# A change to a kernel

A Trainium2 kernel in Tile for eight cores. Each change is traced through the code before it is run; then its result is given, and at the end why.

## The inputs

From the reference program:

~~~python
D_MODEL = 2048
BATCH = 1
SEQ = 256
DEPTH = 1
N_META = 16
LEAD = 128
N_PAD = LEAD - N_META
MIX_WIDTH = D_MODEL
ATTN_HEADS = 8
ATTN_QK_DIM = 64
ATTN_V_DIM = 2 * ATTN_QK_DIM
ATTN_WIDTH = ATTN_HEADS * ATTN_V_DIM
DN_HEADS = 8
DN_DK = 128
DN_DV = 128
DN_WIDTH = DN_HEADS * DN_DV
CONV_K = 4
CHUNK = 64
Q_BLOCK = 128
FFN_HIDDEN = -(-8 * D_MODEL // (3 * 256)) * 256
EPS = 1e-6
NEG = -1e30
A_Q = ATTN_HEADS * 2 * ATTN_QK_DIM
A_K = ATTN_HEADS * 2 * ATTN_QK_DIM
A_V = ATTN_WIDTH
D_Q = DN_HEADS * DN_DK
D_K = DN_HEADS * DN_DK
D_V = DN_WIDTH
D_Z = DN_WIDTH
D_B = DN_HEADS
D_A = DN_HEADS
COL_SIZES = (A_Q, A_K, A_V, D_Q, D_K, D_V, D_Z, D_B, D_A)
SPLITS = tuple(int(s) for s in np.cumsum(COL_SIZES)[:-1])
IN_COLS = int(sum(COL_SIZES))
CONV_CH = D_Q + D_K + D_V
kernel_name = "hymba_diffattn_gdn_alibi_meta"
_drawn_inputs = setup_float32
def setup_float32(seed: int = 0) -> dict:
    key = jax.random.key(0)
    ks = jax.random.split(key, 20)
    f32 = jnp.float32
    def normal(k, shape, scale):
        return jax.random.normal(k, shape, f32) * scale
    def gain(k, shape):
        return 1.0 + 0.02 * jax.random.normal(k, shape, f32)
    dt = jnp.exp(jax.random.uniform(ks[13], (DEPTH, DN_HEADS), f32,
                                    math.log(1e-3), math.log(1e-1)))
    return {
        "x": normal(ks[0], (BATCH, SEQ, D_MODEL), 1.0),
        "meta_tokens": normal(ks[1], (N_META, D_MODEL), 1.0),
        "attn_norm_w": gain(ks[2], (DEPTH, D_MODEL)),
        "w_in": normal(ks[3], (DEPTH, D_MODEL, IN_COLS), D_MODEL ** -0.5),
        "q_norm_w": gain(ks[4], (DEPTH, ATTN_QK_DIM)),
        "k_norm_w": gain(ks[5], (DEPTH, ATTN_QK_DIM)),
        "lambda_q1": normal(ks[6], (DEPTH, ATTN_QK_DIM), 0.1),
        "lambda_k1": normal(ks[7], (DEPTH, ATTN_QK_DIM), 0.1),
        "lambda_q2": normal(ks[8], (DEPTH, ATTN_QK_DIM), 0.1),
        "lambda_k2": normal(ks[9], (DEPTH, ATTN_QK_DIM), 0.1),
        "subln_w": gain(ks[10], (DEPTH, ATTN_V_DIM)),
        "conv_w": normal(ks[11], (DEPTH, CONV_CH, CONV_K), CONV_K ** -0.5),
        "a_log": jnp.log(jax.random.uniform(ks[12], (DEPTH, DN_HEADS), f32, 1.0, 16.0)),
        "dt_bias": dt + jnp.log(-jnp.expm1(-dt)),
        "o_norm_w": gain(ks[14], (DEPTH, DN_DV)),
        "w_out": normal(ks[15], (DEPTH, MIX_WIDTH, D_MODEL), MIX_WIDTH ** -0.5),
        "ffn_norm_w": gain(ks[16], (DEPTH, D_MODEL)),
        "w_gate": normal(ks[17], (DEPTH, D_MODEL, FFN_HIDDEN), D_MODEL ** -0.5),
        "w_up": normal(ks[18], (DEPTH, D_MODEL, FFN_HIDDEN), D_MODEL ** -0.5),
        "w_down": normal(ks[19], (DEPTH, FFN_HIDDEN, D_MODEL), FFN_HIDDEN ** -0.5),
    }
def setup_float32(seed=0):
    import zlib
    import numpy as np
    out = dict(_drawn_inputs(seed))
    spreads = {}
    factors = {'q_norm_w': 6.302,
     'k_norm_w': 5.383,
     'lambda_q1': 4.22,
     'lambda_k2': 8.0,
     'subln_w': 4.808,
     'o_norm_w': 7.491,
     'ffn_norm_w': 4.589}
    for name, (base, spread) in spreads.items():
        noise = np.random.default_rng([zlib.crc32(name.encode()), seed]).standard_normal(out[name].shape)
        drawn = base * np.exp(spread * noise) if base else spread * noise
        out[name] = __import__('jax').numpy.asarray(drawn.astype(out[name].dtype))
    for name, factor in factors.items():
        out[name] = (out[name] * factor).astype(out[name].dtype)
    return out
def setup_inputs():
    return {k: jnp.asarray(v).astype(jnp.bfloat16) for k, v in setup_float32(0).items()}
~~~

## The kernel

This version passes the check below. Parts that the changes do not touch are left out, as marked.

~~~python
from contextlib import ExitStack
import numpy as np
import concourse.bass as bass
from concourse import mybir
F = mybir.ActivationFunctionType
OP = mybir.AluOpType
AX = mybir.AxisListType
BF = mybir.dt.bfloat16
F32 = mybir.dt.float32
ALL = ("core_a", "core_b", "hbm")
NM = 16
NT = 272
KT = 16
# ... lines 14 to 18 left out
def _tables():
    import ml_dtypes
    i = np.arange(128)
    ident = np.eye(128)
    tg = (i[:, None] > i[None, :]).astype(np.float32)
    lev = []
    for s in range(1, NLV + 1):
        same = (i[:, None] >> s) == (i[None, :] >> s)
        lo = ((i[:, None] >> (s - 1)) & 1) == 0
# ... lines 28 to 31 left out
    bias = np.zeros((8, 128, 144 + 272))
    for h in range(8):
        sl = 2.0 ** (-(h + 1))
        for c0, q0, nk in ((0, 16, 144), (144, 144, 272)):
# ... lines 36 to 39 left out
    sel = np.zeros((8, 2, 8), np.float32)
    for h in range(8):
        sel[h, :, h] = 1.0
    return cb, bias.astype(ml_dtypes.bfloat16), sel
def kernel(tc, ins, outs):
    nc = tc.nc
    V, S, G, T, SP = nc.vector, nc.scalar, nc.gpsimd, nc.tensor, nc.sync
# ... lines 47 to 50 left out
    out = outs[0]
    with ExitStack() as top:
# ... lines 53 to 59 stand in the diff
            return sb.tile(shape, dt, name=name)
        def ps(tag, dt=F32):
            return pp.tile([128, 512 if dt == F32 else 1024], dt, name="ps_" + tag + "L" + str(__import__("sys")._getframe(1).f_lineno), tag=tag, bufs=NB[tag])
# ... lines 63 to 99 stand in the diff
                    live[j] = n
        S.preload_act_table_set("natural_log_exp_and_others")
        pid = SP.partition_id()
        xT = eb.tile([128, KT, NT], BF, name="xT")
        S.dma_start_transpose(out=xT[:, :, 16:144], in_=ins["x"][0, 0:128, :])
        S.dma_start_transpose(out=xT[:, :, 144:272], in_=ins["x"][0, 128:256, :])
        vt1 = st([16, 128], BF, "vt1")
        G.dma_start(out=vt1[:], in_=ins["attn_norm_w"][0].rearrange("(k p) -> k p", p=128))
        cb = st([128, 2 * 128], BF, "cb")
        G.dma_start(out=cb[:], in_=cb_d[:, 0:256])
        ident, tg = cb[:, 0:128], cb[:, 128:256]
        meta = eb.tile([16, 2048], BF, name="meta")
        G.dma_start(out=meta[:], in_=ins["meta_tokens"][:, :])
# ... lines 113 to 117 left out
        sel = st([128, 2, 8], F32, "sel")
# ... lines 119 to 121 left out
        vt2 = st([8, 128], BF, "vt2")
# ... lines 123 to 126 left out
        G.dma_start(out=hv[:, 0, :], in_=ins["a_log"][0:1, :].to_broadcast([128, 8]))
        G.dma_start(out=hv[:, 1, :], in_=ins["dt_bias"][0:1, :].to_broadcast([128, 8]))
        for r, nm in ((2, "q_norm_w"), (3, "k_norm_w")):
# ... lines 130 to 146 left out
        wdk = load_w(4096, "wdk")
# ... lines 148 to 155 left out
        wk_ = load_w(1024, "wk_")
        wq = load_w(0, "wq")
        bias = st([128, 416], BF, "bias")
        SP.dma_start(out=bias[:], in_=bias_d[bass.ds(pid * 128, 128), :])
        wdv = load_w(5120, "wdv")
        wdq = load_w(3072, "wdq")
        wz = load_w(6144, "wz")
        ones = st([128, 128], BF, "ones")
        V.memset(ones[:], 1.0)
        eps = st([128, 1], F32, "eps")
        V.memset(eps[:], 1e-6)
        lq = st([128, 1], F32, "lq")
        V.memset(lq[:], float(np.log(128.0 ** -0.5)))
# ... lines 169 to 172 left out
        blk = st([128, 128], BF, "blk")
        V.memset(blk[:], 0.0)
        V.memset(blk[0:64, 0:64], 1.0)
        V.memset(blk[64:128, 64:128], 1.0)
        one1 = st([1, 1], F32, "one1")
        V.memset(one1[:], 1.0)
        ones_f = st([128, 128], F32, "ones_f")
        V.memset(ones_f[:], 1.0)
        bat = st([128, 4, 2], F32, "bat")
        bar = st([128, 3, 2, 8], F32, "bar")
        V.memset(bar[:, 0], 0.0)
        xin = {}
        for nm in ("dk", "dv", "dq"):
            xin[nm] = st([128, 3 + NT], BF, "xin_" + nm)
            V.memset(xin[nm][:, 0:3], 0.0)
        p = ps("s")
        for _ in range(40):
            T.matmul(p[:, 0:128], ones[:], ones[:], start=True, stop=True)
        p = ps("s", BF)
        T.transpose(p[:, 0:16], vt1[:], ident[0:16, 0:16])
        vc1 = st([128, 16], F32, "vc1")
        V.tensor_copy(vc1[:], p[:, 0:16])
        p = ps("s", BF)
        for k in range(KT):
            T.transpose(p[:, 16 * k : 16 * k + 16], meta[:, 128 * k : 128 * k + 128], ident[0:16, 0:16])
# ... lines 198 to 216 left out
        xw = eb.tile([128, KT, NT], BF, name="xw")
# ... lines 218 to 222 left out
        le = leo[:, 0:128]
# ... lines 224 to 233 left out
        def silu(e, m):
            S.activation(e, m, F.Exp, scale=-1.0)
            S.activation(e, e, F.Ln, bias=1.0)
            S.activation(e, e, F.Exp, scale=-1.0)
        def rsq(dst, src, scale, bias_ap, lbias=None):
            S.activation(dst, src, F.Ln, bias=bias_ap, scale=scale)
            if lbias is None:
                S.activation(dst, dst, F.Exp, scale=-0.5)
            else:
                S.activation(dst, dst, F.Exp, scale=-0.5, bias=lbias)
# ... lines 244 to 334 stand in the diff
        nbeta = st([128, 3], F32, "nbeta")
        dec0 = st([16, NT], F32, "dec0")
        dec1 = st([128, 256], F32, "dec1")
# ... lines 338 to 367 stand in the diff
                )
                T.matmul(
                    gr[:, 16:NT], ghl[:, 1, e : e + 1].to_broadcast([128, 128]), leo[:], start=False, stop=False
                )
# ... lines 372 to 398 stand in the diff
        u0 = st([16, 4, 16], BF, "u0")
# ... lines 400 to 440 stand in the diff
                V.tensor_tensor(
                    x[:].rearrange("p a b -> p (a b)")[:, lo:],
                    q[0:n, lo : 2 * n],
                    x_[:].rearrange("p a b -> p (a b)")[:, lo:],
                    op=OP.add,
                )
            xts[c] = x[:, 1, :]
        qs = st([128, 256], BF, "qs")
        qn = st([128, 256], BF, "qn")
        vs = st([128, NT], BF, "vs")
        a0 = st([16, 256], BF, "a0")
        a1 = st([128, 256], BF, "a1")
        a2 = st([128, 128], BF, "a2")
        v0 = st([16, 128], BF, "v0")
# ... lines 455 to 483 stand in the diff
        wk2 = st([128, 2], F32, "wk2")
        nlam = st([128, 1], F32, "nlam")
        sub8 = st([128, 1], F32, "sub8")
        vc = st([128, 8], F32, "vc")
        kz = st([128, 2, NT], F32, "kz")
# ... lines 489 to 497 stand in the diff
            lam = st([128, 1], F32, "lam")
            V.tensor_tensor(lam[:], vc[:, 6:7], vc[:, 7:8], op=OP.mult)
# ... lines 500 to 631 stand in the diff
                inverse(us[0], 128, 7, 1),
# ... lines 633 to 641 stand in the diff
        rs_ = [st([128, 8, 2, 128], BF, f"og{h}") for h in range(2)]
        h2a = [st([128, 8, 258], BF, f"h2a{h}") for h in range(2)]
# ... lines 644 to 654 left out
        with tc.collective(replica_groups=[list(range(8))], shared_outs=shared, sems=12) as cc:
            sems = list(cc.sems)
            def bcast(dst, src, pat):
                sm = sems.pop(0)
                n = cc.remote_dma_broadcast_einops(dst[:], src[:], remote_sem=sm, repeat=pat)
                cc.wait_inc(sm, n, acquire=[dst[:]])
            for h in range(2):
                bcast(rs_[h], osend[h], "R p a t -> S p R a t")
            for t in GU0:
                G.tensor_copy(t[:, 8, 0:1], osend[1][:, 1, 0:1])
# ... lines 665 to 671 stand in the diff
                            ph[:, 128 * c : 128 * c + 128],
                            wo[:, 8 * a + r, 128 * c : 128 * c + 128],
# ... lines 674 to 678 left out
                h2f.append(hf)
# ... lines 680 to 713 left out
            for h in range(2):
# ... lines 715 to 718 left out
                r2s.append(r2)
            for ch, (c0, n) in enumerate(CH):
                for h in range(2):
                    r2 = r2s[h]
                    pg, pu = ps("pj"), ps("s")
                    for k in range(KT):
                        l = h2a[h][:, k // 2, 128 * (k % 2) : 128 * (k % 2) + 128]
                        T.matmul(pg[:, 0:n], l, wg[ch][:, k, :], start=(k == 0), stop=(k == KT - 1))
                        T.matmul(pu[:, 0:n], l, wu[ch][:, k, :], start=(k == 0), stop=(k == KT - 1))
                    sg = wk.tile([128, 384], F32, name="sg")
# ... lines 729 to 735 stand in the diff
                        t = st([128, 3, 128], BF, f"tA{h}")
                        V.tensor_copy(t[:].rearrange("p a b -> p (a b)"), q[:, 0:384])
                        bcast(hA[h], t, "R p a t -> S p R a t")
                    else:
                        for j in range(2):
                            T.transpose(q[:, 128 * j : 128 * j + 128], hd[:, 128 * j : 128 * j + 128], ident)
                        T.transpose(q[0:64, 256:384], hd[:, 256:320], ident)
                        t = st([128, 2, 128], BF, f"tB{h}")
                        V.tensor_copy(t[:].rearrange("p a b -> p (a b)"), q[:, 0:256])
                        bcast(hB[h], t, "R p a t -> S p R a t")
                        t = st([64, 128], BF, f"tC{h}")
# ... lines 747 to 753 stand in the diff
                            po[:, 0:256], hA[h][:, r, j, :], wd[:, r, j, :], start=(r == 0 and j == 0), stop=False
                        )
                for r in range(8):
                    for j in range(2):
                        T.matmul(po[:, 0:256], hB[h][:, r, j, :], wd[:, r, 3 + j, :], start=False, stop=False)
                for r in range(8):
                    T.matmul(po[:, 0:256], hC[h][:, r, :], wdl[:, r, :], start=False, stop=(r == 7))
                ft = st([128, 256], BF, f"ft{h}")
                V.tensor_tensor(ft[:], po[:, 0:256], h2t[h][:], op=OP.add)
                bcast(fin[h], ft, "R p f -> S p R f")
# ... lines 764 to 767 left out
~~~

## The check

Each version is built for the chip and then run in the instruction-level simulator with its race detector on. The run must end, and the outputs must be finite and agree with the reference within bounds. A version can fail by a data race, a semaphore race, a deadlock, NaN or inf, wrong values, a read of memory that it has not written, or a refusal by the build. The simulator fills memory that was never written with NaN and refuses most reads of bytes that still belong to an earlier tile. Tile gives a tile its slot at its first write; tiles of one tag take their slots in the order in which the code first writes them, while other ready work may be reordered; a deadlock over slots is found when the kernel is built. The race detector takes semaphore waits and drains, with what follows from them, as order. Queue order serves between TensorE's matmuls and transposes, except in the row-tile case below; on another engine it does not order a compute instruction's write after an earlier compute instruction's read, whatever the distance. It also counts as data races, when nothing orders them, two engines on one PSUM bank and 32-partition quadrant, reads included; two matmuls from different row tiles of one tiling mode into one bank and quadrant; and two Pool instructions in which different Q7 cores both read or both write the same 16 partitions, the cores being counted from each operand's start partition. A wait on an engine's compute instruction covers its earlier compute instructions. Most reads of SBUF or PSUM bytes last written under another tensor's name are refused, padding included.

## Change 1, to the kernel above

~~~diff
--- before.py
+++ after.py
@@ -53,7 +53,7 @@
         sb = top.enter_context(tc.sbuf_pool(name="sb", bufs=1))
         wk = top.enter_context(tc.sbuf_pool(name="wk", bufs=2))
         pp = top.enter_context(tc.psum_pool(name="ps", bufs=1))
-        NB = {"pj": 2, "s": 3, "a": 2, "o": 1}
+        NB = {"pj": 2, "s": 6}
         es = ExitStack()
         eb = es.enter_context(tc.sbuf_pool(name="eb", bufs=1))
         def st(shape, dt, name):
@@ -63,37 +63,35 @@
         def drive(ready, *gens):
             free = {}
             made = dict(ready)
-            live = []
-            def pull(g, t):
+            hop = {"P": 0.2, "V": 0.14, "A": 0.14, "G": 0.14, "": 0.0}
+            banks = NB["s"]
+            def pull(g, t, last):
                 try:
-                    ops, need, sets = next(g)
+                    y = next(g)
                 except StopIteration:
                     return None
-                ops = [(o[0], float(o[1:])) for o in ops.split()]
-                return [g, t, ops, need.split(), sets.split()]
-            def start(s):
-                if any(n not in made for n in s[3]):
-                    return None
-                t = max([s[1]] + [made[n] for n in s[3]]) + 0.08
-                return max(t, free.get(s[2][0][0], 0.0))
-            live = [s for s in (pull(g, 0.0) for g in gens) if s]
+                y = (y, "", "") if isinstance(y, str) else y + ("",) * (3 - len(y))
+                o = y[0].rstrip("+-")
+                return [g, t, o[0], float(o[1:]), y[0][len(o) :], y[1].split(), y[2].split(), last]
+            live = [s for s in (pull(g, 0.0, "") for g in gens) if s]
             while live:
                 best = None
                 for j, s in enumerate(live):
-                    t = start(s)
-                    if t is not None and (best is None or t < best[0] - 1e-9):
+                    if any(n not in made for n in s[5]) or ("+" in s[4] and banks == 0):
+                        continue
+                    t = max([s[1]] + [made[n] for n in s[5]]) + (hop[s[7]] if s[7] != s[2] else 0.06)
+                    t = max(t, free.get(s[2], 0.0))
+                    if best is None or t < best[0] - 1e-9:
                         best = (t, j)
-                assert best is not None, [s[3] for s in live]
+                assert best is not None, [s[5] for s in live]
                 t, j = best
-                s = live[j]
-                last = s[2][0][0]
-                for e, d in s[2]:
-                    t = max(t + (0.08 if e != last else 0.0), free.get(e, 0.0)) + d
-                    free[e] = t
-                    last = e
-                for n in s[4]:
-                    made[n] = t
-                n = pull(s[0], t)
+                g, _, e, d, io, _, sets, _ = live[j]
+                banks += io.count("-") - io.count("+")
+                t += d
+                free[e] = t
+                for n in sets:
+                    made[n] = t + (0.14 if e == "P" else 0.08)
+                n = pull(g, t, e)
                 if n is None:
                     live.pop(j)
                 else:
@@ -244,91 +242,121 @@
         rstd = st([128, NT], F32, "rstd")
         rtok = st([128, 3], F32, "rtok")
         def norm_x():
-            pss = ps("a")
+            for g in range(8):
+                yield "V0.4", "x", f"xw{g}"
+                for j in range(2 * g, 2 * g + 2):
+                    V.tensor_scalar(xw[:, j, :], xT[:, j, :], vc1[:, j : j + 1], None, op0=OP.mult)
+        def sumsq():
+            sqs = [eb.tile([128, 4, NT], BF, name=f"sq{g}") for g in range(2)]
             for g in range(4):
-                yield "V0.8 A1.0", "x", f"xw{g}"
-                for j in range(4 * g, 4 * g + 4):
-                    V.tensor_scalar(xw[:, j, :], xT[:, j, :], vc1[:, j : j + 1], None, op0=OP.mult)
-                sq = wk.tile([128, 4, NT], BF, name="sq")
+                yield "A1.0", "x", ""
+                sq = sqs[g % 2]
                 S.activation(sq[:], xT[:, 4 * g : 4 * g + 4, :], F.Square)
-                yield "P0.6", "", ""
+                if g == 0:
+                    yield "P0.6+"
+                    pss = ps("s")
+                else:
+                    yield "P0.6"
                 for j in range(4):
                     T.matmul(pss[:, 0:NT], ones[:], sq[:, j, :], start=(g + j == 0), stop=(g + j == 6))
-            yield "A0.7", "", "rstd"
+            yield "A0.7-", "", "rstd"
             S.activation(rstd[:], pss[:, 0:NT], F.Ln, bias=eps[:], scale=1.0 / 2048)
             S.activation(rstd[:], rstd[:], F.Exp, scale=-0.5)
-            yield "P0.2 V0.14", "", "rtok"
+            yield "P0.2+"
             p = ps("s")
             for c, (t0, n) in enumerate(TB):
                 T.matmul(p[0:n, c : c + 1], rstd[0:1, t0 : t0 + n], one1[:], start=True, stop=True)
+            yield "V0.14-", "", "rtok"
             V.tensor_copy(rtok[0:16, 0:1], p[0:16, 0:1])
             V.tensor_copy(rtok[:, 1:3], p[:, 1:3])
-        va0 = st([16, 128], BF, "va0")
-        va = st([128, 2, 128], BF, "va")
+        vb = st([128, 3, 144], F32, "vb")
+        va = st([128, 3, 128], BF, "va")
         r_k = st([128, NT], F32, "r_k")
         r_q = st([128, 256], F32, "r_q")
         zr = st([128, 256], F32, "zr")
+        PJ = ("dk", "v", "k", "q", "dv", "dq", "z")
+        PW = {"dk": (wdk, 0), "k": (wk_, 0), "q": (wq, 16), "dv": (wdv, 0), "dq": (wdq, 0), "z": (wz, 16)}
+        pjt = {}
         def projections():
-            for nm in ("dk", "v", "k", "q", "dv", "dq", "z"):
-                q = ps("pj")
+            for i, nm in enumerate(PJ):
+                wait = f"p_{PJ[i - 2]}" if i >= 2 else ""
                 if nm == "v":
                     for c, (t0, n) in enumerate(TB):
                         for g in range(2):
-                            yield "P0.6", f"w_v xw{2 * g + 1}", ""
+                            yield "P0.6", f"w_v xw{4 * g + 3} {wait}", "pp_v" if c + g == 3 else ""
+                            if c + g == 0:
+                                pjt[nm] = ps("pj")
                             for k in range(8 * g, 8 * g + 8):
                                 T.matmul(
-                                    q[0:n, 144 * c : 144 * c + 144],
+                                    pjt[nm][0:n, 144 * c : 144 * c + 144],
                                     xw[:, k, t0 : t0 + n],
                                     wv[:, k, :],
                                     start=(k == 0),
                                     stop=(k == KT - 1),
                                 )
-                    yield "V0.14 A0.25 V0.14 A0.25 V0.14 A0.25", "rtok", "p_v"
+                    continue
+                w, lo = PW[nm]
+                for g in range(8):
+                    yield "P0.28", f"w_{nm} xw{g} {wait}", "pp_" + nm if g == 7 else ""
+                    if g == 0:
+                        pjt[nm] = ps("pj")
+                    for k in range(2 * g, 2 * g + 2):
+                        T.matmul(
+                            pjt[nm][:, 0 : NT - lo], w[:, k, :], xw[:, k, lo:], start=(k == 0), stop=(k == KT - 1)
+                        )
+        def evictions():
+            for nm in PJ:
+                if nm == "v":
                     for c, (t0, n) in enumerate(TB):
-                        s_ = q[0:n, 144 * c : 144 * c + 144]
+                        yield "V0.28", "pp_v rtok", "p_v" if c == 2 else ""
                         V.tensor_scalar(
-                            bar[0:n, c].rearrange("p a b -> p (a b)"),
-                            s_[:, 128:144],
-                            rtok[0:n, c : c + 1],
-                            None,
-                            op0=OP.mult,
-                        )
-                        S.activation(
-                            va0[:] if c == 0 else va[:, c - 1, :], s_[:, 0:128], F.Copy, scale=rtok[0:n, c : c + 1]
+                            vb[0:n, c, :], pjt[nm][0:n, 144 * c : 144 * c + 144], rtok[0:n, c : c + 1], None, op0=OP.mult
                         )
                     continue
-                w, lo = {"dk": (wdk, 0), "k": (wk_, 0), "q": (wq, 16), "dv": (wdv, 0), "dq": (wdq, 0), "z": (wz, 16)}[nm]
-                for g in range(4):
-                    yield "P0.57", f"w_{nm} xw{g}", ""
-                    for k in range(4 * g, 4 * g + 4):
-                        T.matmul(q[:, 0 : NT - lo], w[:, k, :], xw[:, k, lo:], start=(k == 0), stop=(k == KT - 1))
-                yield "V0.36", "rstd", "p_" + nm
+                lo = PW[nm][1]
+                yield "V0.36", f"rstd pp_{nm}", "p_" + nm
                 dst = {"k": r_k, "q": r_q, "z": zr}.get(nm)
                 V.tensor_tensor(
-                    xin[nm][:, 3:] if dst is None else dst[:], q[:, 0 : NT - lo], rstd[:, lo:], op=OP.mult
+                    xin[nm][:, 3:] if dst is None else dst[:], pjt[nm][:, 0 : NT - lo], rstd[:, lo:], op=OP.mult
                 )
+        def silu(e, m):
+            yield "A0.32"
+            S.activation(e, m, F.Exp, scale=-1.0)
+            yield "A0.32"
+            S.activation(e, e, F.Ln, bias=1.0)
+            yield "A0.32"
+            S.activation(e, e, F.Exp, scale=-1.0)
         def dn_conv(o, c, lo, name):
             x_ = xin[name]
             n = NT - lo
-            yield "P0.57 V0.35", "p_" + name, ""
+            yield "P0.57+", "p_" + name
             y = ps("s")
             for j in range(4):
                 T.matmul(y[:, 0:n], dg[:, c, j, :], x_[:, lo + j : lo + j + n], start=(j == 0), stop=(j == 3))
+            yield "V0.35-"
             m = st([128, n], F32, "m_" + name)
             V.tensor_scalar(m[:], y[:, 0:n], -40.0, None, op0=OP.max)
-            yield "A0.96 V0.35", "", ""
-            e = wk.tile([128, NT], F32, name="e_silu")
-            silu(e[:, 0:n], m[:])
-            V.tensor_tensor(o[:], m[:], e[:, 0:n], op=OP.mult)
-        def l2n(o, s_, n, lbias, sets):
-            yield "V0.2 P0.14 A0.7 V0.35", "", sets
-            q = wk.tile([128, NT], BF, name="sq_l2")
-            V.tensor_tensor(q[:, 0:n], s_[:], s_[:], op=OP.mult)
+            e = eb.tile([128, n], F32, name="e_" + name)
+            yield from silu(e[:], m[:])
+            yield "V0.35"
+            V.tensor_tensor(o[:], m[:], e[:], op=OP.mult)
+        def l2n(o, s_, n, lbias, sets, name):
+            yield "V0.2"
+            q = st([128, n], BF, "sq_" + name)
+            V.tensor_tensor(q[:], s_[:], s_[:], op=OP.mult)
+            yield "P0.14+"
             z = ps("s")
-            T.matmul(z[:, 0:n], ones[:], q[:, 0:n], start=True, stop=True)
-            r = wk.tile([128, NT], F32, name="r_l2")
-            rsq(r[:, 0:n], z[:, 0:n], 1.0, eps[:], lbias)
-            V.tensor_tensor(o[:], s_[:], r[:, 0:n], op=OP.mult)
+            T.matmul(z[:, 0:n], ones[:], q[:], start=True, stop=True)
+            yield "A0.37-"
+            r = eb.tile([128, n], F32, name="r_" + name)
+            S.activation(r[:], z[:, 0:n], F.Ln, bias=eps[:])
+            yield "A0.32"
+            if lbias is None:
+                S.activation(r[:], r[:], F.Exp, scale=-0.5)
+            else:
+                S.activation(r[:], r[:], F.Exp, scale=-0.5, bias=lbias)
+            yield "V0.35", "", sets
+            V.tensor_tensor(o[:], s_[:], r[:], op=OP.mult)
         ks = st([128, NT], BF, "ks")
         kn = st([128, NT], BF, "kn")
         beta = st([128, 3], F32, "beta")
@@ -338,30 +366,42 @@
         dec2 = st([128, 128], F32, "dec2")
         def dn_k():
             yield from dn_conv(ks, 1, 0, "dk")
-            yield from l2n(kn, ks, NT, None, "kn")
+            yield from l2n(kn, ks, NT, None, "kn", "dk")
         def decays():
-            yield "V0.5 A0.1", "p_v", ""
+            yield "V0.5", "p_v"
             bam = st([128, 4, 2, 8], F32, "bam")
-            V.tensor_tensor(bam[:, 0:3], bar[:], sel[:, None, :, :].to_broadcast([128, 3, 2, 8]), op=OP.mult)
+            ba_v = vb[:, :, 128:144].rearrange("p c (a h) -> p c a h", a=2)
+            V.tensor_tensor(bam[:, 0:3], ba_v, sel[:, None, :, :].to_broadcast([128, 3, 2, 8]), op=OP.mult)
             V.tensor_tensor(bam[:, 3], hv[:], sel[:], op=OP.mult)
             V.tensor_reduce(bat[:], bam[:], axis=AX.X, op=OP.add)
             V.tensor_scalar(bat[:, 0:3, 1], bat[:, 0:3, 1], bat[:, 3, 1:2], None, op0=OP.add)
+            yield "A0.1"
             nega = st([128, 1], F32, "nega")
             S.activation(nega[:], bat[:, 3, 0:1], F.Exp)
-            yield "V0.2 A0.2 V0.3", "", "gt"
+            yield "V0.2"
             gt = st([128, 3], F32, "gt")
             nab = st([128, 3], F32, "nab")
             V.scalar_tensor_tensor(nab[:], bat[:, 0:3, 1], -1.0, bat[:, 0:3, 1], op0=OP.mult, op1=OP.min)
-            V.tensor_scalar(nega[:], nega[:], -1.0, None, op0=OP.mult)
+            V.tensor_scalar(beta[:], bat[:, 0:3, 0], -40.0, None, op0=OP.max)
+            yield "A0.3"
             S.activation(nab[:], nab[:], F.Exp)
             S.activation(nab[:], nab[:], F.Ln, bias=1.0)
+            S.activation(beta[:], beta[:], F.Exp, scale=-1.0)
+            yield "V0.35"
+            V.tensor_scalar(nega[:], nega[:], -1.0, None, op0=OP.mult)
             V.scalar_tensor_tensor(gt[:], bat[:, 0:3, 1], 0.0, nab[:], op0=OP.max, op1=OP.add)
             V.tensor_scalar(gt[:], gt[:], nega[:], None, op0=OP.mult)
             ghl = st([128, 3, 2], BF, "ghl")
             V.tensor_copy(ghl[:, :, 0], gt[:])
             V.tensor_tensor(ghl[:, :, 1], gt[:], ghl[:, :, 0], op=OP.subtract)
-            yield "P1.1 V0.14 V0.4 V0.4 V0.26 A0.32 A0.2 A0.32", "", "dec"
+            yield "P1.0++"
             gr, gc = ps("s"), ps("s")
+            T.matmul(gc[0:16, 0:2], le[0:16, 0:16], ghl[0:16, 0, :], start=True, stop=True)
+            T.matmul(gc[:, 2:4], ones[0:16, :], ghl[0:16, 0, :], start=True, stop=False)
+            T.matmul(gc[:, 2:4], le, ghl[:, 1, :], start=False, stop=True)
+            T.matmul(gc[:, 4:6], ones[0:16, :], ghl[0:16, 0, :], start=True, stop=False)
+            T.matmul(gc[:, 4:6], ones[:], ghl[:, 1, :], start=False, stop=False)
+            T.matmul(gc[:, 4:6], le, ghl[:, 2, :], start=False, stop=True)
             for e in range(2):
                 T.matmul(
                     gr[:, 0:NT], ghl[0:16, 0, e : e + 1].to_broadcast([16, 128]), leo0[:], start=(e == 0), stop=False
@@ -372,27 +412,21 @@
                 T.matmul(
                     gr[:, 144:NT], ghl[:, 2, e : e + 1].to_broadcast([128, 128]), le, start=False, stop=(e == 1)
                 )
-            T.matmul(gc[0:16, 0:2], le[0:16, 0:16], ghl[0:16, 0, :], start=True, stop=True)
-            T.matmul(gc[:, 2:4], ones[0:16, :], ghl[0:16, 0, :], start=True, stop=False)
-            T.matmul(gc[:, 2:4], le, ghl[:, 1, :], start=False, stop=True)
-            T.matmul(gc[:, 4:6], ones[0:16, :], ghl[0:16, 0, :], start=True, stop=False)
-            T.matmul(gc[:, 4:6], ones[:], ghl[:, 1, :], start=False, stop=False)
-            T.matmul(gc[:, 4:6], le, ghl[:, 2, :], start=False, stop=True)
+            yield "V0.3-", "", "beta"
             ncol = st([128, 3], F32, "ncol")
+            V.tensor_scalar(beta[:], beta[:], 1.0, None, op0=OP.add)
             V.tensor_reduce(ncol[0:16, 0:1], gc[0:16, 0:2], axis=AX.X, op=OP.add, negate=True)
             V.tensor_reduce(
                 ncol[:, 1:3], gc[:, 2:6].rearrange("p (b e) -> p b e", b=2), axis=AX.X, op=OP.add, negate=True
             )
-            for d, n, c, lo in ((dec1, 128, 1, 16), (dec2, 128, 2, 144), (dec0, 16, 0, 0)):
-                V.tensor_scalar(d[:], gr[0:n, lo:NT], ncol[0:n, c : c + 1], 0.0, op0=OP.add, op1=OP.min)
-            for d in (dec1, dec2, dec0):
-                S.activation(d[:], d[:], F.Exp)
-            yield "V0.07 A0.1 V0.25", "", "beta"
-            V.tensor_scalar(beta[:], bat[:, 0:3, 0], -40.0, None, op0=OP.max)
-            S.activation(beta[:], beta[:], F.Exp, scale=-1.0)
-            V.tensor_scalar(beta[:], beta[:], 1.0, None, op0=OP.add)
             V.reciprocal(beta[:], beta[:])
             V.tensor_scalar(nbeta[:], beta[:], -1.0, None, op0=OP.mult)
+            for d, n, c, lo, w in ((dec1, 128, 1, 16, "V0.4"), (dec2, 128, 2, 144, "V0.26"), (dec0, 16, 0, 0, "V0.4-")):
+                yield w
+                V.tensor_scalar(d[:], gr[0:n, lo:NT], ncol[0:n, c : c + 1], 0.0, op0=OP.add, op1=OP.min)
+            for c, d in ((1, dec1), (2, dec2), (0, dec0)):
+                yield "A0.31", "", f"dec{c}"
+                S.activation(d[:], d[:], F.Exp)
         w0 = st([16, NT], BF, "w0")
         w1 = st([128, 256], BF, "w1")
         w2 = st([128, 128], BF, "w2")
@@ -400,41 +434,51 @@
         us = [eb.tile([128, NLV, 128], BF, name=f"u{c}") for c in (1, 2)]
         xts = {}
         def lower():
-            yield "P0.13 V0.93", "kn dec beta", "u1"
-            kk = ps("s")
-            T.matmul(kk[:, 0:256], kn[:, 16:144], kn[:, 16:272], start=True, stop=True)
-            V.scalar_tensor_tensor(w1[:], kk[:, 0:256], nbeta[:, 1:2], dec1[:], op0=OP.mult, op1=OP.mult)
+            yield "P0.13+", "kn"
+            k1 = ps("s")
+            T.matmul(k1[:, 0:256], kn[:, 16:144], kn[:, 16:272], start=True, stop=True)
+            yield "P0.07+"
+            k2 = ps("s")
+            T.matmul(k2[:, 0:128], kn[:, 144:272], kn[:, 144:272], start=True, stop=True)
+            yield "P0.14+"
+            k0 = ps("s")
+            T.matmul(k0[0:16, 0:NT], kn[:, 0:16], kn[:], start=True, stop=True)
+            yield "V0.4-", "dec1 beta"
+            V.scalar_tensor_tensor(w1[:], k1[:, 0:256], nbeta[:, 1:2], dec1[:], op0=OP.mult, op1=OP.mult)
+            yield "V0.54", "", "u1"
             V.tensor_tensor(us[0][:], w1[:, None, 0:128].to_broadcast([128, NLV, 128]), lev[:], op=OP.mult)
-            yield "P0.07 V0.8", "", "u2"
-            kk = ps("s")
-            T.matmul(kk[:, 0:128], kn[:, 144:272], kn[:, 144:272], start=True, stop=True)
-            V.scalar_tensor_tensor(w2[:], kk[:, 0:128], nbeta[:, 2:3], dec2[:], op0=OP.mult, op1=OP.mult)
+            yield "V0.26-", "dec2"
+            V.scalar_tensor_tensor(w2[:], k2[:, 0:128], nbeta[:, 2:3], dec2[:], op0=OP.mult, op1=OP.mult)
+            yield "V0.54", "", "u2"
             V.tensor_tensor(us[1][:], w2[:, None, 0:128].to_broadcast([128, NLV, 128]), lev[:], op=OP.mult)
-            yield "P0.14 V0.41 G0.3", "", "u0"
-            kk = ps("s")
-            T.matmul(kk[0:16, 0:NT], kn[:, 0:16], kn[:], start=True, stop=True)
-            V.scalar_tensor_tensor(w0[:], kk[0:16, 0:NT], nbeta[0:16, 0:1], dec0[:], op0=OP.mult, op1=OP.mult)
+            yield "V0.41-", "dec0"
+            V.scalar_tensor_tensor(w0[:], k0[0:16, 0:NT], nbeta[0:16, 0:1], dec0[:], op0=OP.mult, op1=OP.mult)
+            yield "G0.4", "", "u0"
             G.tensor_tensor(u0[:], w0[:, None, 0:16].to_broadcast([16, 4, 16]), lev[0:16, 0:4, 0:16], op=OP.mult)
         def inverse(u, n, levels, c):
             f = n / 128
-            yield f"V0.14 P0.07 V{0.06 + 0.07 * f}", f"u{c}", ""
+            yield "V0.14", f"u{c}"
             x = wk.tile([n, 2, n], BF, name=f"inv{c}")
             V.tensor_tensor(x[:, 1, :], u[:, 0, :], ident[0:n, 0:n], op=OP.add)
+            yield "P0.07+"
             q = ps("s", BF)
             T.transpose(q[0:n, 0:n], x[:, 1, :], ident[0:n, 0:n])
+            yield "V0.13-"
             V.tensor_copy(x[:, 0, :], q[0:n, 0:n])
             for s in range(2, levels + 1):
-                yield f"P0.1 A{0.06 + 0.1 * f}", "", ""
+                yield "P0.08+"
                 q = ps("s")
                 T.matmul(q[0:n, 0:n], u[:, s - 1, :], x[:, 0, :], start=True, stop=True)
+                yield f"A{0.06 + 0.1 * f}-"
                 y = wk.tile([n, n], BF, name=f"invy{c}")
                 S.copy(y[:], q[0:n, 0:n])
                 last = s == levels
-                yield f"P0.17 V{0.08 + 0.26 * f}", "", f"t{c}" if last else ""
+                yield "P0.15+"
                 q = ps("s")
                 if not last:
                     T.matmul(q[0:n, 0:n], x[:, 1, :], y[:], start=True, stop=True)
                 T.matmul(q[0:n, n : 2 * n], y[:], x[:, 1, :], start=True, stop=True)
+                yield f"V{0.08 + 0.26 * f}-", "", f"t{c}" if last else ""
                 x_ = x
                 x = wk.tile([n, 2, n], BF, name=f"inv{c}")
                 lo = n if last else 0
@@ -455,29 +499,34 @@
         v12 = st([128, 2, 128], BF, "v12")
         def dn_q():
             yield from dn_conv(qs, 0, 16, "dq")
-            yield from l2n(qn, qs, 256, lq[:], "qn")
-            yield "P0.13 V0.53", "kn dec beta", ""
-            kk = ps("s")
-            T.matmul(kk[:, 0:256], kn[:, 16:144], qn[:], start=True, stop=True)
-            V.scalar_tensor_tensor(a1[:], kk[:, 0:256], beta[:, 1:2], dec1[:], op0=OP.mult, op1=OP.mult)
+            yield from l2n(qn, qs, 256, lq[:], "qn", "dq")
+            yield "P0.13+", "kn"
+            k1 = ps("s")
+            T.matmul(k1[:, 0:256], kn[:, 16:144], qn[:], start=True, stop=True)
+            yield "P0.13+"
+            k0 = ps("s")
+            T.matmul(k0[0:16, 0:256], kn[:, 0:16], qn[:], start=True, stop=True)
+            yield "P0.07+"
+            k2 = ps("s")
+            T.matmul(k2[:, 0:128], kn[:, 144:272], qn[:, 128:256], start=True, stop=True)
+            yield "V0.4-", "dec0 dec1 dec2 beta"
+            V.scalar_tensor_tensor(a1[:], k1[:, 0:256], beta[:, 1:2], dec1[:], op0=OP.mult, op1=OP.mult)
+            yield "V0.13"
             V.tensor_tensor(a1[:, 0:128], a1[:, 0:128], le, op=OP.mult)
-            yield "P0.13 V0.4", "", ""
-            kk = ps("s")
-            T.matmul(kk[0:16, 0:256], kn[:, 0:16], qn[:], start=True, stop=True)
+            yield "V0.4-", "", "aa0"
             V.scalar_tensor_tensor(
-                a0[:], kk[0:16, 0:256], beta[0:16, 0:1], dec0[:, 16:NT], op0=OP.mult, op1=OP.mult
+                a0[:], k0[0:16, 0:256], beta[0:16, 0:1], dec0[:, 16:NT], op0=OP.mult, op1=OP.mult
             )
-            yield "P0.07 V0.4", "", "aa"
-            kk = ps("s")
-            T.matmul(kk[:, 0:128], kn[:, 144:272], qn[:, 128:256], start=True, stop=True)
-            V.scalar_tensor_tensor(a2[:], kk[:, 0:128], beta[:, 2:3], dec2[:], op0=OP.mult, op1=OP.mult)
+            yield "V0.4-", "", "aa1"
+            V.scalar_tensor_tensor(a2[:], k2[:, 0:128], beta[:, 2:3], dec2[:], op0=OP.mult, op1=OP.mult)
             V.tensor_tensor(a2[:], a2[:], le, op=OP.mult)
         def dn_v():
             yield from dn_conv(vs, 2, 0, "dv")
-            yield "P0.4 V0.33", "", "v12"
+            yield "P0.4+"
             p = ps("s", BF)
             for c, (t0, n) in enumerate(TB):
                 T.transpose(p[0:n, 128 * c : 128 * c + 128], vs[:, t0 : t0 + n], ident)
+            yield "V0.33-", "", "v12"
             V.tensor_copy(v0[:], p[0:16, 0:128])
             V.tensor_copy(v12[:].rearrange("p a b -> p (a b)"), p[:, 128:384])
         wq8 = st([128, 1], F32, "wq8")
@@ -489,9 +538,10 @@
         qa = st([128, 256], F32, "qa")
         osend = [st([128, 2, 128], BF, f"osend{h}") for h in range(2)]
         def att_consts():
-            yield "P0.05 V0.5", "vt2", ""
+            yield "P0.05+", "vt2"
             p = ps("s", BF)
             T.transpose(p[:, 0:8], vt2[:], ident[0:8, 0:8])
+            yield "V0.5-"
             V.tensor_copy(vc[:], p[:, 0:8])
             V.tensor_scalar(wq8[:], vc[:, 2:3], 0.125, None, op0=OP.mult)
             V.tensor_scalar(wk2[:], mlo[:], vc[:, 3:4], None, op0=OP.mult)
@@ -500,132 +550,157 @@
             lam2 = st([128, 2], F32, "lam2")
             V.tensor_scalar(lam2[:], mlo[:], lam[:], None, op0=OP.mult)
             V.tensor_scalar(sub8[:], vc[:, 4:5], 0.8, None, op0=OP.mult)
-            yield "P0.05 A0.06 V0.14", "", "vc"
+            yield "P0.05+"
             p = ps("s")
             T.matmul(p[:, 0:2], ones_f[:], lam2[:], start=True, stop=True)
+            yield "A0.06-"
             S.activation(lam2[:], p[:, 0:2], F.Exp)
+            yield "V0.14", "", "vc"
             V.tensor_tensor(nlam[:], lam2[:, 1:2], lam2[:, 0:1], op=OP.subtract)
             V.tensor_scalar(nlam[:], nlam[:], -0.2, None, op0=OP.add)
         def qk_norm(r, n, name):
-            yield "V0.35 P0.14 A0.7", "vc p_" + name, ""
-            q = wk.tile([128, NT], BF, name="sq_qk")
-            V.tensor_tensor(q[:, 0:n], r[:], r[:], op=OP.mult)
+            yield "V0.35", "vc p_" + name
+            q = st([128, n], BF, "sqn_" + name)
+            V.tensor_tensor(q[:], r[:], r[:], op=OP.mult)
+            yield "P0.14+"
             z = ps("s")
-            T.matmul(z[:, 0:n], blk[:], q[:, 0:n], start=True, stop=True)
-            rr = wk.tile([128, NT], F32, name="rr_qk")
-            rsq(rr[:, 0:n], z[:, 0:n], 1.0 / 64, eps[:])
+            T.matmul(z[:, 0:n], blk[:], q[:], start=True, stop=True)
+            yield "A0.37-"
+            rr = eb.tile([128, n], F32, name="rr_" + name)
+            S.activation(rr[:], z[:, 0:n], F.Ln, bias=eps[:], scale=1.0 / 64)
+            yield "A0.32"
+            S.activation(rr[:], rr[:], F.Exp, scale=-0.5)
             if name == "k":
                 for m in range(2):
-                    yield "V0.41", "", ""
+                    yield "V0.41", "", f"kz{m}"
                     V.scalar_tensor_tensor(kz[:, m, :], r[:], wk2[:, m : m + 1], rr[:], op0=OP.mult, op1=OP.mult)
             else:
-                yield "V0.4", "", ""
-                V.scalar_tensor_tensor(qa[:], r[:], wq8[:], rr[:, 0:256], op0=OP.mult, op1=OP.mult)
-        pts = []
+                yield "V0.4", "", "qa"
+                V.scalar_tensor_tensor(qa[:], r[:], wq8[:], rr[:], op0=OP.mult, op1=OP.mult)
+        pts = {}
+        prs = {}
+        asum = [st([128, 2], F32, f"asum{h}") for h in range(2)]
+        def scores(h, m):
+            nk = 144 + 128 * h
+            yield f"P{nk * 0.0026}+", f"bias qa kz{m}"
+            s_ = ps("s")
+            T.matmul(s_[:, 0:nk], ident, bias[:, 144 * h : 144 * h + nk], start=True, stop=False)
+            T.matmul(s_[:, 0:nk], qa[:, 128 * h : 128 * h + 128], kz[:, m, 0:nk], start=False, stop=True)
+            yield f"V{0.07 + nk / 1000}"
+            mx = st([128, 1], F32, f"mx{h}{m}")
+            V.tensor_reduce(mx[:], s_[:, 0:nk], axis=AX.X, op=OP.max, negate=True)
+            yield f"A{0.2 + nk / 1000}-", "", f"e{h}{m}"
+            e = st([128, nk], F32, f"pexp{h}{m}")
+            S.activation(e[:], s_[:, 0:nk], F.Exp, bias=mx[:], accum_out=asum[h][:, m : m + 1])
+            prs[h, m] = e
         def softmax(h):
             nk = 144 + 128 * h
-            pr = []
-            sm = st([128, 2], F32, f"asum{h}")
-            for m in range(2):
-                yield f"P{nk * 0.0026} V{0.07 + nk / 1000} A{0.2 + nk / 1000}", "bias", ""
-                s_ = ps("s")
-                T.matmul(s_[:, 0:nk], ident, bias[:, 144 * h : 144 * h + nk], start=True, stop=False)
-                T.matmul(s_[:, 0:nk], qa[:, 128 * h : 128 * h + 128], kz[:, m, 0:nk], start=False, stop=True)
-                mx = wk.tile([128, 1], F32, name=f"mx{m}")
-                V.tensor_reduce(mx[:], s_[:, 0:nk], axis=AX.X, op=OP.max, negate=True)
-                e = wk.tile([128, NT], F32, name=f"pexp{m}")
-                S.activation(e[:, 0:nk], s_[:, 0:nk], F.Exp, bias=mx[:], accum_out=sm[:, m : m + 1])
-                pr.append(e)
-            yield f"V{0.42 + 0.28 + 0.13 * h}", "", ""
+            sm = asum[h]
+            yield f"V{0.42 + 0.07 * h}", f"e{h}0 e{h}1 vc"
+            pr = [prs[h, 0], prs[h, 1]]
             V.reciprocal(sm[:], sm[:])
             V.tensor_tensor(sm[:, 1:2], sm[:, 1:2], nlam[:], op=OP.mult)
-            V.tensor_scalar(pr[1][:, 0:nk], pr[1][:, 0:nk], sm[:, 1:2], None, op0=OP.mult)
-            pm = wk.tile([128, NT], BF, name="pm")
-            V.scalar_tensor_tensor(pm[:, 0:nk], pr[0][:, 0:nk], sm[:, 0:1], pr[1][:, 0:nk], op0=OP.mult, op1=OP.add)
-            yield f"P{0.3 + 0.1 * h} A0.16 V{0.13 + 0.07 * h}", "", ""
+            V.tensor_scalar(pr[1][:], pr[1][:], sm[:, 1:2], None, op0=OP.mult)
+            yield f"V{0.28 + 0.13 * h}"
+            pm = st([128, nk], BF, f"pm{h}")
+            V.scalar_tensor_tensor(pm[:], pr[0][:], sm[:, 0:1], pr[1][:], op0=OP.mult, op1=OP.add)
+            yield f"P{0.3 + 0.1 * h}+"
             q = ps("s", BF)
             T.transpose(q[0:16, 0:128], pm[:, 0:16], ident)
             for c in range(h + 1):
                 T.transpose(q[:, 128 + 128 * c : 256 + 128 * c], pm[:, 16 + 128 * c : 144 + 128 * c], ident)
+            yield f"V{0.26 + 0.07 * h}-"
             pt0 = st([16, 128], BF, f"pt0{h}")
             pt = st([128, 128 + 128 * h], BF, f"pt{h}")
-            S.copy(pt0[:], q[0:16, 0:128])
+            V.tensor_copy(pt0[:], q[0:16, 0:128])
             V.tensor_copy(pt[:], q[:, 128 : 256 + 128 * h])
-            pts.append((pt0, pt))
-        def att_out(h):
-            pt0, pt = pts[h]
-            yield f"P{0.14 + 0.07 * h} A0.16", "p_v", ""
-            po = ps("a")
-            T.matmul(po[:, 0:128], va0[:], pt0[:], start=True, stop=False)
+            yield f"P{0.14 + 0.07 * h}+", "va"
+            po = ps("s")
+            T.matmul(po[:, 0:128], va[0:16, 0, :], pt0[:], start=True, stop=False)
             for c in range(h + 1):
-                T.matmul(po[:, 0:128], va[:, c, :], pt[:, 128 * c : 128 * c + 128], start=False, stop=(c == h))
-            q = wk.tile([128, 128], BF, name="sq_oa")
+                T.matmul(po[:, 0:128], va[:, 1 + c, :], pt[:, 128 * c : 128 * c + 128], start=False, stop=(c == h))
+            yield "A0.16"
+            q = st([128, 128], BF, f"sq_oa{h}")
             S.activation(q[:], po[:, 0:128], F.Square)
-            yield "P0.07 A0.45 V0.26", "", ""
+            yield "P0.07"
             T.matmul(po[:, 256:384], ones[:], q[:], start=True, stop=True)
-            rr = wk.tile([128, 128], F32, name="rr_oa")
-            rsq(rr[:], po[:, 256:384], 1.0 / 128, eps[:])
+            yield "A0.25"
+            rr = st([128, 128], F32, f"rr_oa{h}")
+            S.activation(rr[:], po[:, 256:384], F.Ln, bias=eps[:], scale=1.0 / 128)
+            yield "A0.2"
+            S.activation(rr[:], rr[:], F.Exp, scale=-0.5)
+            yield "V0.26-"
             V.scalar_tensor_tensor(osend[h][:, 0, :], po[:, 0:128], sub8[:], rr[:], op0=OP.mult, op1=OP.mult)
-        def attention():
-            yield from att_consts()
-            yield from qk_norm(r_k, NT, "k")
-            yield from qk_norm(r_q, 256, "q")
-            for h in range(2):
-                yield from softmax(h)
-                yield from att_out(h)
+        def att_v():
+            yield "G0.5", "p_v", "va"
+            G.tensor_copy(va[0:16, 0, :], vb[0:16, 0, 0:128])
+            G.tensor_copy(va[:, 1:3, :], vb[:, 1:3, 0:128])
         gz = st([128, 256], F32, "gz")
         def z_gate():
-            yield "V0.2 A0.9 V0.4", "p_z vc", "gz"
+            yield "V0.2", "p_z vc"
             V.tensor_scalar(zr[:], zr[:], -40.0, None, op0=OP.max)
-            e = wk.tile([128, NT], F32, name="e_silu")
-            silu(e[:, 0:256], zr[:])
-            V.scalar_tensor_tensor(gz[:], zr[:], vc[:, 5:6], e[:, 0:256], op0=OP.mult, op1=OP.mult)
+            e = eb.tile([128, 256], F32, name="e_z")
+            yield from silu(e[:], zr[:])
+            yield "V0.4", "", "gz"
+            V.scalar_tensor_tensor(gz[:], zr[:], vc[:, 5:6], e[:], op0=OP.mult, op1=OP.mult)
+        ys = {}
+        tt = [st([128, 128], F32, f"t_od{h}") for h in range(2)]
         def dn_out():
-            yield "P0.05 V0.2", "t0 v12", ""
+            yield "P0.05+", "t0 v12"
             q = ps("s")
             T.matmul(q[0:16, 0:128], xts[0], v0[:], start=True, stop=True)
+            yield "V0.2-"
             y0 = st([16, 128], BF, "y0")
             V.tensor_copy(y0[:], q[0:16, 0:128])
-            ys = [y0]
-            tt = []
+            ys[0] = y0
             for h in range(2):
-                yield "P0.2 V0.2", "", ""
+                yield "P0.2+"
                 q = ps("s")
                 T.matmul(q[:, 0:128], ident, v12[:, h, :], start=True, stop=False)
                 T.matmul(q[:, 0:128], w0[:, 16 + 128 * h : 144 + 128 * h], ys[0][:], start=False, stop=(h == 0))
                 if h == 1:
                     T.matmul(q[:, 0:128], w1[:, 128:256], ys[1][:], start=False, stop=True)
+                yield "V0.2-"
                 r_ = st([128, 128], BF, f"rhs{h}")
                 V.tensor_copy(r_[:], q[:, 0:128])
-                yield "P0.07 V0.2", f"t{h + 1}", ""
+                yield "P0.07+", f"t{h + 1}"
                 q = ps("s")
                 T.matmul(q[:, 0:128], xts[1 + h], r_[:], start=True, stop=True)
+                yield "V0.2-", "", f"y{h + 1}"
                 y = st([128, 128], BF, f"y{h + 1}")
                 V.tensor_copy(y[:], q[:, 0:128])
-                ys.append(y)
-                yield "P0.2 A0.16", "aa", ""
-                po = ps("o")
-                T.matmul(po[:, 0:128], ys[0][:], a0[:, 128 * h : 128 * h + 128], start=True, stop=False)
-                T.matmul(po[:, 0:128], ys[1][:], a1[:, 128 * h : 128 * h + 128], start=False, stop=(h == 0))
-                if h == 1:
-                    T.matmul(po[:, 0:128], ys[2][:], a2[:], start=False, stop=True)
-                q = wk.tile([128, 128], BF, name="sq_od")
-                S.activation(q[:], po[:, 0:128], F.Square)
-                yield "P0.07 A0.45 V0.2", "", ""
-                T.matmul(po[:, 256:384], ones[:], q[:], start=True, stop=True)
-                rr = wk.tile([128, 128], F32, name="rr_od")
-                rsq(rr[:], po[:, 256:384], 1.0 / 128, eps[:])
-                tt.append(st([128, 128], F32, f"t_od{h}"))
-                V.tensor_tensor(tt[h][:], po[:, 0:128], rr[:], op=OP.mult)
-            for h in range(2):
-                yield "V0.2", "gz", ""
-                V.tensor_tensor(osend[h][:, 1, :], tt[h][:], gz[:, 128 * h : 128 * h + 128], op=OP.mult)
-        ready = dict(x=15.2, w_dk=18.2, w_v=22.0, w_k=25.6, w_q=28.5, w_dv=31.7, w_dq=34.7, w_z=37.6, vt2=17.0, bias=29.0)
+                ys[1 + h] = y
+        def dn_o(h):
+            yield "P0.2+", f"aa{h} y{h + 1}"
+            po = ps("s")
+            T.matmul(po[:, 0:128], ys[0][:], a0[:, 128 * h : 128 * h + 128], start=True, stop=False)
+            T.matmul(po[:, 0:128], ys[1][:], a1[:, 128 * h : 128 * h + 128], start=False, stop=(h == 0))
+            if h == 1:
+                T.matmul(po[:, 0:128], ys[2][:], a2[:], start=False, stop=True)
+            yield "A0.16"
+            q = st([128, 128], BF, f"sq_od{h}")
+            S.activation(q[:], po[:, 0:128], F.Square)
+            yield "P0.07"
+            T.matmul(po[:, 256:384], ones[:], q[:], start=True, stop=True)
+            yield "A0.25"
+            rr = st([128, 128], F32, f"rr_od{h}")
+            S.activation(rr[:], po[:, 256:384], F.Ln, bias=eps[:], scale=1.0 / 128)
+            yield "A0.2"
+            S.activation(rr[:], rr[:], F.Exp, scale=-0.5)
+            yield "V0.2-"
+            V.tensor_tensor(tt[h][:], po[:, 0:128], rr[:], op=OP.mult)
+            yield "V0.2", "gz"
+            V.tensor_tensor(osend[h][:, 1, :], tt[h][:], gz[:, 128 * h : 128 * h + 128], op=OP.mult)
+        ready = dict(
+            x=15.2, w_dk=18.3, w_v=22.1, w_k=25.8, w_q=28.7, w_dv=31.9, w_dq=34.8, w_z=37.8, vt2=16.5, bias=29.0
+        )
         PE, ACT, DVE = mybir.EngineType.PE, mybir.EngineType.Activation, mybir.EngineType.DVE
         with tc.manual_schedule(engines={PE, ACT, DVE}):
             drive(
                 ready,
                 norm_x(),
+                sumsq(),
+                evictions(),
                 dn_k(),
                 decays(),
                 lower(),
@@ -633,9 +708,20 @@
                 inverse(us[1], 128, 7, 2),
                 inverse(u0, 16, 4, 0),
                 dn_out(),
-                attention(),
+                dn_o(0),
+                softmax(0),
+                dn_o(1),
+                softmax(1),
+                dn_q(),
                 dn_v(),
-                dn_q(),
+                att_consts(),
+                qk_norm(r_k, NT, "k"),
+                qk_norm(r_q, 256, "q"),
+                scores(0, 0),
+                scores(0, 1),
+                scores(1, 0),
+                scores(1, 1),
+                att_v(),
                 z_gate(),
                 projections(),
             )
@@ -665,7 +751,7 @@
             load_gu(*GU0, 0, (1,))
             h2f = []
             for h in range(2):
-                ph = ps("a")
+                ph = ps("s")
                 for c in range(2):
                     for i, (a, r) in enumerate([(a, r) for a in range(2) for r in range(8)]):
                         T.matmul(
@@ -729,7 +815,7 @@
                     S.activation(sg[:, 0:n], pg[:, 0:n], F.Silu, scale=r2[:])
                     hd = wk.tile([128, 384], BF, name="hd")
                     V.scalar_tensor_tensor(hd[:, 0:n], pu[:, 0:n], r2[:], sg[:, 0:n], op0=OP.mult, op1=OP.mult)
-                    q = ps("o", BF)
+                    q = ps("s", BF)
                     if ch == 0:
                         for j in range(3):
                             T.transpose(q[:, 128 * j : 128 * j + 128], hd[:, 128 * j : 128 * j + 128], ident)
@@ -747,7 +833,7 @@
                         V.tensor_copy(t[:], q[0:64, 256:384])
                         bcast(hC[h], t, "R p t -> S p R t")
             for h in range(2):
-                po = ps("a")
+                po = ps("s")
                 for r in range(8):
                     for j in range(3):
                         T.matmul(
~~~

### Trace

1. Hunks in order.
- NB: PSUM tags become pj 2, s 6; tags a and o go.
- `drive`: one engine per yield, hop costs, a bank count fed by `+` and `-`.
- norm_x split into norm_x and sumsq; squares move to eb tiles sq0, sq1.
- New vb [128,3,144] F32, va [128,3,128] BF; va0 goes, bar is no longer written by projections. Projections and evictions split, joined by `pjt` and names pp_*.
- silu, dn_conv, l2n: per-name tiles instead of wk tiles.
- decays: reads vb in place of bar; gc matmuls before gr; beta earlier; dec0..2 set separately.
- lower, inverse, dn_q, dn_v: yields split, several s tiles held at once.
- attention: scores, softmax and att_v split; dn_out and dn_o split.
- driver list; FFN and output tiles move from a and o to s.

2. Banks. Each ps tile is one 2 KiB bank: 512 F32 or 1024 BF. Before 2+3+2+1 = 8; after 2+6 = 8. This fits the 8 banks.

3. Does `drive` parse its yields? "P0.2+" gives o = "P0.2", io "+". "P1.0++" takes two. `isinstance(y, str)` pads to ("",""); two-tuples pad by one. decays takes gr and gc with "++", yet the guard is only `banks == 0`. With banks at 1 the count would go to -1; both tiles are then first written by the same block. gc is freed by the V0.3- step and gr by the last "V0.4-" for dec0. If the pick ever met one free bank, gr/gc would wait on an earlier tile. PE is in order, but that tile's remaining steps can need PE only in the po tiles of softmax and dn_o (the "P0.07" into po[:,256:384]), and dn_o waits for aa, which needs dec. A softmax po open at that moment needs r_k, r_q and scores, late in the chain, while decays waits only for p_v and its short chain. A cycle is unlikely, though the exact modelled times cannot be formed.

4. pj, two slots. Order dk, v, k, q, dv, dq, z. For i = 2, "k" waits p_dk; i = 4, "dv" waits p_k; last, "z" (i = 6) waits p_dv. evictions goes in the same order: dk needs `rstd pp_dk`; v needs `pp_v rtok`. rstd and rtok come from sumsq, which needs only x. `pjt[nm]` is created in the body after the g == 0 yield, and pp_* is set only at the last group, so evictions never reads a missing key. Closed by `"pp_" + nm if g == 7`. For "v", c+g == 3 occurs at c=2, g=1 only (c=0..2, g=0..1), the last trip.

5. sumsq. g+j == 0 first only, g+j == 6 at g=3, j=3. One group of 16 matmuls in one bank. The read by `S.activation(rstd...)` follows stop, a dependency Tile orders. sq alternates two eb tiles; g=2 rewrites sq0 after the g=0 matmuls read it, the tracked WAR that Tile turns into a wait.

6. vb: who writes it? Only the line in evictions: `vb[0:n, c, :], pjt[nm][0:n, 144 * c : 144 * c + 144], rtok[0:n, c : c + 1]`. TB gives n = 16 for c = 0 (rtok[0:16, 0:1] and `t0 : t0 + n` over 16+128+128 = 272), n = 128 for c = 1, 2. So vb[0:16,0,:], vb[:,1,:], vb[:,2,:] are written. vb[16:128,0,:] is not.

7. Is that part read? decays: `ba_v = vb[:, :, 128:144].rearrange(...)` then `V.tensor_tensor(bam[:, 0:3], ba_v, sel...)`. Shape [128,3,2,8]: all 128 partitions, c = 0 included. Partitions 16 to 127 of c = 0, 16 floats each, are read with no writer. The earlier form read bar, and `V.memset(bar[:, 0], 0.0)` filled exactly this gap. That memset still stands, but on bar, which nothing reads in the printed code. No memset names vb, and vb is created inside the changed hunk at its `st(...)`, after the constants section, so a left-out unchanged line before it cannot write it. `st` uses the bufs=1 pool under a unique name, so the bytes are fresh: NaN in the simulator.

8. Does the NaN travel? bam[16:128,0] is NaN, and bat[16:128,0,:] with it after the reduce; then nab, gt and ghl in column 0. Later uses: `ghl[0:16, 0, :]`, `beta[0:16, 0:1]`, `nbeta[0:16, 0:1]`: only rows 0:16. Columns 1 and 2 use vb that is written. So the output need not turn NaN; the unwritten read itself is what the check refuses. It happens on every schedule, because no order of instructions writes these bytes.

9. att_v: `va[0:16, 0, :]` from `vb[0:16, 0, 0:128]` and `va[:, 1:3, :]` from `vb[:, 1:3, 0:128]` stay inside the written part. Both operands are SBUF, legal for GpSimd; both start at partition 0, so core k keeps partitions 16k to 16k+15 in each. att_out reads `va[0:16, 0, :]`: fine.

10. gc groups: [0:16,0:2] alone; 2:4 opened and closed; 4:6 opened and closed. They are sequential, so a start clears bits of finished groups only, data kept, as the Trainium skill's PSUM page states. gr is another bank. gc reads: rows 0:16 of columns 0:2, all rows of 2:6, all written.

11. po in softmax and dn_o: ACT reads po[:,0:128], PE then writes po[:,256:384] in the same bank, ACT reads that, DVE reads 0:128. Each step depends on the one before through Tile's same-bank tracking. The start flag clears bits and not data, so po[:,0:128] remains.

12. Names: aa0, aa1 are set in dn_q, y1, y2 in dn_out; dn_o(0) waits `aa0 y1`. a1's mask step comes before aa0, a2's before the end of the aa1 block. dn_o(1) additionally uses a2 and ys[2]: set by then. kz0, kz1, qa and e{h}{m} all have setters. inverse waits on u0..u2, set by lower.

13. FFN: pu and q share tag s, at most two live per trip of six; ph and po likewise. SBUF growth is a few KiB of per-name tiles against dropped wk pairs; the total cannot be formed.

14. Forecast: the certain fault is the first DVE instruction of decays, which reads vb[16:128,0,128:144], never written. The possible bank-count weakness of step 3 ranks below it. Its kind is an unwritten read, with NaN as the by-product.

Verdict before the run: it reads memory that it has not written, or goes out of bounds (chance of passing: 5 in 100).

### Result

The version read memory that it had not written, or went out of bounds.

~~~text
concourse.bass_interp.WorkerFailure: Worker process crashed during simulation: 1 (exit code 1), 2 (exit code 1), 3 (exit code 1), 4 (exit code 1), 5 (exit code 1), 6 (exit code 1), 7 (exit code 1), 8 (exit code 1)
Worker 1 raised RuntimeError: Attempt to read data for sbuf tensor vb_285 (id: 48) accessed memory that's partially uninitialized
(The other workers' errors are in this exception's `raised`, and on stderr.)
~~~

## Trying a fix

Steps 6 and 7 found this fault: vb_285, called partially uninitialized by Worker 1, is the tile vb, whose partitions 16 to 127 at c = 0 are unwritten. The repair must give vb's columns 128:144 the zeros that bar had, before evictions write the first 16 rows.

~~~diff
--- before.py
+++ after.py
@@ -271,4 +271,5 @@
             V.tensor_copy(rtok[:, 1:3], p[:, 1:3])
         vb = st([128, 3, 144], F32, "vb")
+        V.memset(vb[:, 0, 128:144], 0.0)
         va = st([128, 3, 128], BF, "va")
         r_k = st([128, NT], F32, "r_k")
~~~

The memset covers all 128 partitions of the only part that decays read unwritten; att_v stays inside the evicted part. Evictions overwrite rows 0 to 15 later on the same engine, which Tile orders, and vb's size is unchanged. The failing version already built, so slots and space fitted. A race or a wrong value later in the regrouped steps could still have been hidden, since simulation stopped early. Chance of passing: 85 in 100.

The patched version passed the check.

The run confirms that zeros in `vb[:, 0, 128:144]` cure the fault, and that nothing hidden behind it fails the check; the patched version was not run on a chip. The patch takes back no part of the change. Its memset and the evictions share the Vector engine, so no wait between two engines is added there. `bar` and its memset stay, with no printed reader.

## Why change 1 failed

The check refuses most reads of bytes that no instruction wrote, even when no output depends on them. The `vb` operand of `bam` spans 128 partitions, while the eviction of the 16-token block fills 16. Before the change `V.memset(bar[:, 0], 0.0)` filled the other 112; the change kept that memset on `bar` and gave `vb` none.

On a chip the stale values would likely stay harmless: the VectorE and ScalarE operations of `decays` work per partition, and the printed uses that carry block 0's derived columns further take rows 0:16, such as `ghl[0:16, 0, :]` and `beta[0:16, 0:1]`. Not run.

The trace in hindsight. The trace's forecast was right, for the right cause. Steps 6 and 7 decided it: who writes `vb`, and which partitions `bam` reads. Step 8 rightly keeps the stale rows from the output.

Step 3 is false where it says an earlier tile can need PE again "only in the po tiles of softmax and dn_o": `pss` in `sumsq` takes further PE steps for g = 1 to 3 after its bank is taken. `pss` still cannot be open when `decays` takes its banks, because `p_v` needs `rtok`, which comes after the "A0.7-" step that frees `pss`. Step 3 also leaves out a way to a cycle that needs no further PE step of the earlier tile. The tiles `k1`, `k2` and `k0` of `lower` and of `dn_q` are given back only after steps that wait for `beta` and the `dec` names, and those need `gr` and `gc`. With five of these six tiles open when `decays` takes its banks, `gr` would wait on one of them and it on `gr`; with all six open, `drive` would find no step for `decays`. The patched version keeps the "++" guard and passed, so the bank doubt of step 3 did not bite there.

Step 9 names "att_out", which the change removes; the reader of `va[0:16, 0, :]` is now `softmax`. Step 6 infers TB, a left-out table, from 16+128+128 = 272, and the c=0..2 of step 4 rests on the same table; the `rtok` copies support both.

To carry over. When a new tile replaces one that had a memset for rows that a short block leaves unwritten, check that something writes those rows of the new tile before they are read, or that every read stops at the rows written.
